# A change to a kernel

A Trainium2 kernel in raw Bass for eight cores. Each change is traced through the code before it is run; then its result is given, and at the end why.

## The inputs

From the reference program:

~~~python
D_MODEL = 1024
BATCH = 16
SEQ = 2048
DEPTH = 2
ATT_WIDTH = D_MODEL // 2
HEAD_DIM = 128
ATT_HEADS = ATT_WIDTH // HEAD_DIM
ROT_DIM = HEAD_DIM // 4
ROPE_THETA = 500000.0
MOBA_BLOCK = 256
MOBA_TOPK = 3
Q_CHUNK = 128
POOL_WIDTH = D_MODEL // 2
POOL_WINDOWS = (2, 4, 8, 16)
POOL_GROUPS = len(POOL_WINDOWS)
POOL_GROUP_W = POOL_WIDTH // POOL_GROUPS
EVEN_IN = 4 * ATT_WIDTH + 2 * POOL_WIDTH
S5_WIDTH = D_MODEL // 2
S5_GROUP_IN = 16
S5_GROUPS = S5_WIDTH // S5_GROUP_IN
S5_STATE = 64
CONV_WIDTH = D_MODEL // 2
CONV_K = 31
ODD_IN = 2 * S5_WIDTH + 3 * CONV_WIDTH
N_EVEN = (DEPTH + 1) // 2
N_ODD = DEPTH // 2
EPS = 1e-6
NEG = -1e30
def setup_inputs(seed: int = 0) -> dict:
    key = jax.random.key(seed)
    ks = jax.random.split(key, 24)
    nrm = jax.random.normal
    f32 = jnp.float32
    D = D_MODEL
    x = nrm(ks[0], (BATCH, SEQ, D), f32)
    pre_norm_g = 1.0 + 0.05 * nrm(ks[1], (DEPTH, D), f32)
    post_norm_g = 1.0 + 0.05 * nrm(ks[2], (DEPTH, D), f32)
    e_w_in = nrm(ks[3], (N_EVEN, D, EVEN_IN), f32) * D ** -0.5
    e_pool_w = nrm(ks[4], (N_EVEN, POOL_GROUPS, POOL_GROUP_W, POOL_GROUP_W), f32) * POOL_GROUP_W ** -0.5
    e_pool_scale = 1.0 + 0.05 * nrm(ks[5], (N_EVEN, POOL_WIDTH), f32)
    e_w_out = nrm(ks[6], (N_EVEN, ATT_WIDTH + POOL_WIDTH, D), f32) * (ATT_WIDTH + POOL_WIDTH) ** -0.5
    o_w_in = nrm(ks[7], (N_ODD, D, ODD_IN), f32) * D ** -0.5
    n_idx = jnp.arange(S5_STATE, dtype=f32)
    o_lam_re = -0.5 + 0.01 * nrm(ks[8], (N_ODD, S5_GROUPS, S5_STATE), f32)
    o_lam_im = math.pi * n_idx[None, None, :] + 0.01 * nrm(ks[9], (N_ODD, S5_GROUPS, S5_STATE), f32)
    o_log_dt = jax.random.uniform(ks[10], (N_ODD, S5_GROUPS), f32, math.log(1e-3), math.log(1e-1))
    o_b_re = nrm(ks[11], (N_ODD, S5_GROUPS, S5_STATE, S5_GROUP_IN), f32) * (2.0 * S5_GROUP_IN) ** -0.5
    o_b_im = nrm(ks[12], (N_ODD, S5_GROUPS, S5_STATE, S5_GROUP_IN), f32) * (2.0 * S5_GROUP_IN) ** -0.5
    o_c_re = nrm(ks[13], (N_ODD, S5_GROUPS, S5_GROUP_IN, S5_STATE), f32) * (2.0 * S5_STATE) ** -0.5
    o_c_im = nrm(ks[14], (N_ODD, S5_GROUPS, S5_GROUP_IN, S5_STATE), f32) * (2.0 * S5_STATE) ** -0.5
    o_d = nrm(ks[15], (N_ODD, S5_WIDTH), f32)
    o_glu_w = nrm(ks[16], (N_ODD, S5_WIDTH, 2 * S5_WIDTH), f32) * S5_WIDTH ** -0.5
    o_glu_b = 0.01 * nrm(ks[17], (N_ODD, 2 * S5_WIDTH), f32)
    o_dw = nrm(ks[18], (N_ODD, CONV_K, CONV_WIDTH), f32) * CONV_K ** -0.5
    o_ln_g = 1.0 + 0.05 * nrm(ks[19], (N_ODD, CONV_WIDTH), f32)
    o_ln_b = 0.01 * nrm(ks[20], (N_ODD, CONV_WIDTH), f32)
    o_pw = nrm(ks[21], (N_ODD, CONV_WIDTH, CONV_WIDTH), f32) * CONV_WIDTH ** -0.5
    o_w_out = nrm(ks[22], (N_ODD, S5_WIDTH + CONV_WIDTH, D), f32) * (S5_WIDTH + CONV_WIDTH) ** -0.5
    return {"x": x, "pre_norm_g": pre_norm_g, "post_norm_g": post_norm_g,
            "e_w_in": e_w_in, "e_pool_w": e_pool_w, "e_pool_scale": e_pool_scale, "e_w_out": e_w_out,
            "o_w_in": o_w_in, "o_lam_re": o_lam_re, "o_lam_im": o_lam_im, "o_log_dt": o_log_dt,
            "o_b_re": o_b_re, "o_b_im": o_b_im, "o_c_re": o_c_re, "o_c_im": o_c_im, "o_d": o_d,
            "o_glu_w": o_glu_w, "o_glu_b": o_glu_b, "o_dw": o_dw, "o_ln_g": o_ln_g, "o_ln_b": o_ln_b,
            "o_pw": o_pw, "o_w_out": o_w_out}
~~~

## The kernel

This version passes the check below. Parts that the changes do not touch are left out, as marked.

~~~python
import math
from contextlib import ExitStack
import numpy as np
import concourse.bass as bass
import concourse.mybir as mybir
from concourse.bass_utils import run_bass_kernel_spmd
F32 = mybir.dt.float32
BF16 = mybir.dt.bfloat16
I32 = mybir.dt.int32
ALU = mybir.AluOpType
AF = mybir.ActivationFunctionType
AX = mybir.AxisListType
# ... lines 13 to 80 left out
def build():
# ... lines 82 to 109 left out
    tab_d = dr("tab_scratch", [16, 128, 2, 256], "Internal")
    cw_d = dr("cw_scratch", [32, 128, 640], "Internal", BF16)
    cd = {k: dr("c_" + k, list(s)) for k, s in CONST_SHAPES.items()}
    with ExitStack() as top:
# ... lines 114 to 135 left out
        Y = sbt(top, "Y", [128, 4096], F32)
        R8t = sbt(top, "R8", [128, 9408], F32)
        R8 = R8t[:, :]
# ... lines 139 to 166 left out
        a_s, a_p, a_pv, a_ln, a_ri, a_ot, a_ga = [sem("a_" + k) for k in ("s", "p", "pv", "ln", "ri", "ot", "ga")]
        o_g, o_mm, o_sq, o_ad, o_rt, o_tm, o_x = [sem("o_" + k) for k in ("g", "mm", "sq", "ad", "rt", "tm", "x")]
        o_xr, o_st = [sem(f"o_xr{i}") for i in range(4)], [sem(f"o_st{i}") for i in range(4)]
        p_ld, p_ld1, p_sc, p_dve, p_pool, p_br, p_wc, p_K, p_wv, p_kmm, p_gtr, p_wr, p_cw, p_tabst, p_blst = [
# ... lines 171 to 204 left out
        def loadl1(e, name, b):
# ... lines 206 to 208 left out
            if name == "glu":
                dst, src = t[:, :, :].rearrange("p k n -> p (k n)").rearrange("p (k n) -> p k n", k=4), o_glu_w
            elif name == "pw":
                dst, src = t[:, 0:4, :], o_pw
            elif name in cols:
                dst, src = t[:], o_w_in[:, cols[name] * 512:(cols[name] + 1) * 512]
            else:
                hf = int(name[2])
                dst, src = t[:], o_w_out[:, hf * 512:(hf + 1) * 512]
            e.dma_start(out=dst, in_=src.rearrange("(k p) n -> p k n", p=128)).then_inc(w_ld[j % 3], 16)
        NP = 80
        def l1_stats(e, j, tt):
# ... lines 221 to 225 left out
            else:
                e.wait_ge(o_x, 16 + tt + 1)
            if tt >= 4:
                e.wait_ge(y_tr, o - 3)
            src = xn[tt % 4] if j else tm[tt % 4]
            e.activation(out=hn[tt % 4], in_=src, func=AF.Square, accum_out=nst[:, c0:c0 + 1]).then_inc(n_sq, 1)
# ... lines 232 to 235 left out
        def l1_scale(e, j, tt):
            e.wait_ge(y_rt, 16 * j + tt + 1)
            src = xn[tt % 4] if j else tm[tt % 4]
            e.scalar_tensor_tensor(out=hn[tt % 4], in0=src, scalar=nst[:, 4 * tt + 2:4 * tt + 3], in1=g1[:], op0=ALU.mult, op1=ALU.mult).then_inc(y_hb, 1)
# ... lines 240 to 294 left out
        def out_store(e, r, tt):
            e.wait_ge(o_x, 16 * r + tt + 1)
# ... lines 297 to 325 left out
        def out_add(e, r, tt):
            e.wait_ge(o_tm, 16 * r + tt + 1)
            e.wait_ge(o_xr[tt % 4], 16 * (4 * r + tt // 4 + 1))
            e.tensor_tensor(out=tm[tt % 4], in0=tm[tt % 4], in1=xr[tt % 4], op=ALU.add).then_inc(o_x, 1)
        def layer0(block):
            scale = 1.0 / math.sqrt(HD)
            items = [(qc, hp, kt) for qc in range(4) for hp in range(2) for kt in range(4 * qc + 4)]
            hf = hT[:, :, :].rearrange("p k t -> p (k t)").bitcast(F32)
            hbf = hb2[:, :].bitcast(F32)
            r8 = Region(R8)
            E, PT = r8.bf("E", 8, 128), [r8.bf(f"PT{i}", 2, 512) for i in range(3)]
            ropeC, Mrow = r8.f("ropeC", SEQ)[0:32, :], r8.bf("Mrow", SEQ)
            selall, stab = r8.f("selall", 8, 4, 32), r8.f("stab", 1024)
            onesm, poolw = r8.bf("onesm", 4, 128), r8.bf("poolw", 4, 128)
            gm, top8 = r8.f("gm", 4, 8, 8), r8.f("top8", 4, 8, 8)
            trineg, p32 = r8.bf("trineg", 128), r8.bf("p32", 128)
            kb32, kbar, kmx, pscale = r8.f("kb32", 4, 8), r8.bf("kbar", 4, 8), r8.f("kmx", 8), r8.f("pscale", 4)
            negmask, biasfix, rcnt = r8.f("negmask", 64), r8.f("biasfix", 64), r8.f("rcnt", 64)
            xs = [xb[:, 0, :], xb[:, 1, :]] + [Y[:, i * 1024:(i + 1) * 1024] for i in range(4)]
            r1 = [Y[0:32, 0:512], Y[0:32, 512:1024]]
            r2 = [Y[0:32, 1024:1536], Y[0:32, 1536:2048]]
            qn = Y[:, 0:2048]
            ub = [Y[:, 0:528], Y[:, 528:1056]]
            lev = [Y[:, 1056:1584], Y[:, 1584:2112]]
            mt = [Y[:, 2112:2368].bitcast(BF16), Y[:, 2368:2624].bitcast(BF16)]
            ev = [Y[:, 2624:3136], Y[:, 3136:3648]]
            sqt = [Y[:, 2624:3136].bitcast(BF16).rearrange("p (h t) -> p h t", h=2), Y[:, 3136:3648].bitcast(BF16).rearrange("p (h t) -> p h t", h=2)]
            ot, rinv = Y[:, 2048:3072].rearrange("p (u q) -> p u q", u=2), Y[:, 3072:3584]
            ropeS = xb[0:32, :, :].rearrange("p a n -> p (a n)")
            wrow = Y[:, 0:640].bitcast(BF16).rearrange("p (g n) -> p g n", g=32)
            cwt = [Y[:, 640 + i * 640:1280 + i * 640].bitcast(BF16).rearrange("p (g n) -> p g n", g=2) for i in range(2)]
            mI = Y[:, 1920:1936]
            su = Region(hf)
            PW, bb, bn = su.f("PW", 2, 16, 16), su.f("bb", 2, 16, 16), su.f("bn", 16, 16)
            crB, ciB, scn = su.f("crB", 16, 16), su.f("ciB", 16, 16), su.f("scn", 2, 256)
            over = su.off
            brep, G, CA = su.f("brep", 2, 4, 128), su.f("G", 2, 4, 128), su.f("CA", 2, 4, 16, 9)
            w1, w2 = su.f("w1", 1024), su.f("w2", 1024)
            Kall = su.bf("Kall", 8, 16, 8)
            su.off = over
            xj, ang, uu, rr = su.f("xj", 16, 16), su.f("ang", 2, 256), su.f("uu", 2, 256), su.f("rr", 2, 256)
            ui = su.f("ui", 2, 256).bitcast(I32)
            mg, h1, h2, brB, biB = [su.f(k, 16, 16) for k in ("mg", "h1", "h2", "brB", "biB")]
            sv = Region(hbf)
            toep = sv.bf("toep", 8, 16, 8)
            lrB, liB, dtB, jtab, dtv, x1, th, nr, den, fr, fi = [sv.f(k, 16) for k in ("lrB", "liB", "dtB", "jtab", "dtv", "x1", "th", "nr", "den", "fr", "fi")]
            q1, q2, mS = sv.f("q1", 2, 16), sv.f("q2", 2, 16), sv.f("mS", 8)
            blq = xb[:, :, :].rearrange("p a n -> p (a n)").bitcast(BF16).rearrange("p (a n) -> p a n", a=4)
            wv4 = blq[:, :, 0:512].rearrange("p a (g r m) -> p a g r m", g=2, r=2)
            wc4 = blq[:, :, 512:1024].rearrange("p a (g r m) -> p a g r m", g=2, r=2)
# ... lines 376 to 385 stand in the diff
            loads3 = ((crB, o_cre_B), (ciB, o_cim_B), (brB, o_bre_B), (biB, o_bim_B))
            W = ["v", "q", "k", "ga", "pu", "gb", "wo0", "wo1"]
            def wtile(name, b):
                return wr[(8 * b + W.index(name)) % 3]
            def w_ready(e, name, b):
                j = 8 * b + W.index(name)
                e.wait_ge(w_ld[j % 3], 16 * (j // 3 + 1))
            def norm_slot(call, tt):
                return tt % 6 if call == 0 else tt % 2
            def norm_used(call, tt):
                return tt // 6 + 1 if call == 0 else 3 + tt // 2 + 1
            @block.vector
            def _(e):
                def scale_rows(call, tt):
                    i, o = norm_slot(call, tt), 16 * call + tt
                    e.wait_ge(n_rt, o + 1)
                    e.scalar_tensor_tensor(out=hb[tt % 2], in0=xs[i], scalar=nst[:, 4 * tt + 2:4 * tt + 3], in1=gt[:], op0=ALU.mult, op1=ALU.mult).then_inc(n_hb, 1)
                def turn(call, tt):
                    e.wait_ge(n_tr, 16 * call + tt + 1)
                    e.tensor_copy(out=hT[:, :, tt * 128:(tt + 1) * 128], in_=psb[:, :].rearrange("p (k t) -> p k t", k=8)).then_inc(n_ht, 1)
                def rope(b):
                    def tail(q):
                        c, r = q % 4, q % 2
                        e.wait_ge(i_rot, 32 * b + q + 1)
                        if q >= 2:
                            e.wait_ge(i_rp, 32 * b + q - 1)
                        e.tensor_tensor(out=r2[r], in0=psf[2 + r][0:32, :], in1=ropeS[:, c * 512:(c + 1) * 512], op=ALU.mult).then_inc(i_r2, 1)
                    e.wait_ge(i_c, 80)
                    e.wait_ge(i_rs, 16 * (b + 1))
                    if b:
                        e.wait_ge(o_x, 16 * b)
                    for q in range(32):
                        c = q % 4
                        if q >= 1:
                            tail(q - 1)
                        e.wait_ge(i_qk, 32 * b + q + 1)
                        if q >= 2:
                            e.wait_ge(i_rp, 32 * b + q - 1)
                        e.tensor_tensor(out=r1[q % 2], in0=psf[4 + (16 + q) % 3][0:32, :], in1=ropeC[:, c * 512:(c + 1) * 512], op=ALU.mult).then_inc(i_dve, 1)
                    tail(31)
                def bounds(b):
                    e.wait_ge(i_rp, 32 * (b + 1))
                    if b:
                        e.wait_ge(a_gt, b)
                    for h in range(4):
                        e.tensor_reduce(out=kb32[:, h, :], in_=qkT[:, 4 + h, :].rearrange("p (n s) -> p n s", s=256), axis=AX.X, op=ALU.add).then_inc(a_kx, 1)
                        e.wait_ge(a_nm, 8 * b + h + 1)
# ... lines 433 to 441 left out
                def choose(b):
# ... lines 443 to 446 left out
                    e.tensor_tensor(out=gm, in0=psf[1][:, 0:256].rearrange("p (h i n) -> p h i n", h=4, i=8),
                                    in1=negmask[:, :].rearrange("p (i n) -> p i n", i=8).unsqueeze(1).broadcast_to([128, 4, 8, 8]), op=ALU.add).then_inc(a_sel, 1)
# ... lines 449 to 453 left out
                    e.tensor_tensor(out=gm, in0=gm, in1=top8[:, :, :, 2:3].broadcast_to([128, 4, 8, 8]), op=ALU.is_ge).then_inc(a_sel, 1)
# ... lines 455 to 457 left out
                    if b == 0:
                        e.wait_ge(p_pool, 1)
                    e.tensor_tensor(out=selall[:, :, :, 0:8].rearrange("p i h n -> p h i n"), in0=gm,
                                    in1=biasfix[:, :].rearrange("p (i n) -> p i n", i=8).unsqueeze(1).broadcast_to([128, 4, 8, 8]), op=ALU.add).then_inc(a_sel, 1)
                def rows(b):
                    e.wait_ge(a_selT, b + 1)
                    e.wait_ge(a_st, 2 * (b + 1))
                    for hf in range(2):
                        e.tensor_tensor(out=Mrow[:, 1024 + hf * 512:1536 + hf * 512], in0=psf[hf][:], in1=stab[:, hf * 512:(hf + 1) * 512], op=ALU.subtract).then_inc(a_mrd, 1)
                def pools(b):
                    ch = 44 * b
                    e.wait_ge(a_mr, b + 1)
                    for q in range(16):
# ... lines 471 to 479 left out
                        src = u
                        for lv in range(g + 1):
                            sh = 1 << lv
                            lo = 2 * sh
                            if lv:
                                e.wait_ge(i_ch, ch)
                            e.tensor_tensor(out=lev[lv % 2][:, lo:528], in0=src[:, lo:528], in1=src[:, lo - sh:528 - sh], op=ALU.add).then_inc(i_ch, 1)
                            ch += 1
                            src = lev[lv % 2]
# ... lines 489 to 492 left out
                        ins = e.scalar_tensor_tensor(out=mi, in0=src[:, 16:528], scalar=1.0 / w, in1=u[:, 16:528], op0=ALU.mult, op1=ALU.subtract)
                        if c == 0:
                            e.tensor_tensor(out=src[:, 0:16], in0=src[:, 16:32], in1=rcnt[:, g * 16:(g + 1) * 16], op=ALU.mult).then_inc(i_ch, 1)
                            ch += 1
                            e.wait_ge(i_ch, ch)
                            ins = e.tensor_tensor(out=mi[:, 0:16], in0=src[:, 0:16], in1=u[:, 16:32], op=ALU.subtract)
# ... lines 499 to 502 left out
                def tt_(o, x, y, op):
                    e.wait_ge(p_dve, n[0])
                    e.tensor_tensor(out=o, in0=x, in1=y, op=op).then_inc(p_dve, 1)
                    n[0] += 1
                def ts_(o, x, sc1, op0):
                    e.wait_ge(p_dve, n[0])
                    e.tensor_scalar(out=o, in0=x, scalar1=sc1, scalar2=None, op0=op0).then_inc(p_dve, 1)
                    n[0] += 1
                def cp_(o, x):
                    e.wait_ge(p_dve, n[0])
                    e.tensor_copy(out=o, in_=x).then_inc(p_dve, 1)
                    n[0] += 1
                def pj(t):
                    return t.unsqueeze(2).broadcast_to([128, 16, 16])
                s3 = scn[:, 0, :].rearrange("p (a j) -> p a j", a=16)
                c3 = scn[:, 1, :].rearrange("p (a j) -> p a j", a=16)
                def setup_angles():
                    e.wait_ge(p_ld, 16 * 9)
                    e.wait_ge(p_sc, 2)
                    tt_(x1, lrB, dtv, ALU.mult)
                    tt_(th, liB, dtv, ALU.mult)
                    jb = jtab.unsqueeze(1).broadcast_to([128, 16, 16])
                    tt_(xj, pj(x1), jb, ALU.mult)
                    at["xj"] = n[0]
                    tt_(ang[:, 0, :].rearrange("p (a j) -> p a j", a=16), pj(th), jb, ALU.mult)
                    ts_(ang[:, 1, :], ang[:, 0, :], math.pi / 2, ALU.add)
                    ts_(uu, ang, 1.0 / (2 * math.pi), ALU.mult)
                    cp_(ui, uu)
                    cp_(uu, ui)
                    e.wait_ge(p_dve, n[0])
                    e.scalar_tensor_tensor(out=rr, in0=uu, scalar=-2 * math.pi, in1=ang, op0=ALU.mult, op1=ALU.add).then_inc(p_dve, 1)
                    n[0] += 1
                    at["rr"] = n[0]
                    tt_(q1[:, 0, :], lrB, lrB, ALU.mult)
                    tt_(q1[:, 1, :], liB, liB, ALU.mult)
                    tt_(den, q1[:, 0, :], q1[:, 1, :], ALU.add)
                    e.wait_ge(p_dve, n[0])
                    e.reciprocal(out=den, in_=den).then_inc(p_dve, 1)
                    n[0] += 1
                def setup_input():
                    e.wait_ge(p_sc, 4)
                    e.wait_ge(p_ld1, 64)
                    tt_(PW[:, 0, :, :], mg, c3, ALU.mult)
                    tt_(PW[:, 1, :, :], mg, s3, ALU.mult)
                    cp_(rho[:], mg[:, :, 15])
                    ar, ai = PW[:, 0, :, 6], PW[:, 1, :, 6]
                    ts_(nr, ar, -1.0, ALU.add)
                    tt_(q1[:, 0, :], nr, lrB, ALU.mult)
                    tt_(q1[:, 1, :], ai, liB, ALU.mult)
                    tt_(q2[:, 0, :], ai, lrB, ALU.mult)
                    tt_(q2[:, 1, :], nr, liB, ALU.mult)
                    tt_(fr, q1[:, 0, :], q1[:, 1, :], ALU.add)
                    tt_(fr, fr, den, ALU.mult)
                    tt_(fi, q2[:, 0, :], q2[:, 1, :], ALU.subtract)
                    tt_(fi, fi, den, ALU.mult)
                    tt_(h1, brB, pj(fr), ALU.mult)
                    tt_(h2, biB, pj(fi), ALU.mult)
                    tt_(bb[:, 0, :, :], h1, h2, ALU.subtract)
                    tt_(h1, biB, pj(fr), ALU.mult)
                    tt_(h2, brB, pj(fi), ALU.mult)
                    tt_(bb[:, 1, :, :], h1, h2, ALU.add)
                    ts_(bn, bb[:, 1, :, :], -1.0, ALU.mult)
                    at["bb"] = n[0]
                def prod(dst_r, dst_i, xr_, xi, q, j0, nj):
                    A_ = slice(4 * q, 4 * q + 4)
                    w1_, w2_ = [w[:, 0:64 * nj].rearrange("p (a i j) -> p a i j", a=4, i=16) for w in (w1, w2)]
                    pr = PW[:, 0, A_, j0:j0 + nj].unsqueeze(2).broadcast_to([128, 4, 16, nj])
                    pi_ = PW[:, 1, A_, j0:j0 + nj].unsqueeze(2).broadcast_to([128, 4, 16, nj])
                    br = xr_[:, A_, :].unsqueeze(3).broadcast_to([128, 4, 16, nj])
                    bi = xi[:, A_, :].unsqueeze(3).broadcast_to([128, 4, 16, nj])
                    tt_(w1_, br, pr, ALU.mult)
                    tt_(w2_, bi, pi_, ALU.mult)
                    tt_(dst_r, w1_, w2_, ALU.subtract)
                    tt_(w1_, br, pi_, ALU.mult)
                    tt_(w2_, bi, pr, ALU.mult)
                    tt_(dst_i, w1_, w2_, ALU.add)
                def setup_ca(q):
                    if q:
                        e.wait_ge(p_kmm, 2 * q)
                        e.wait_ge(p_wc, 4 * q)
                    prod(CA[:, 0], CA[:, 1], crB, ciB, q, 7, 9)
                    at["ca", q] = n[0]
                def setup_g(q):
                    if q:
                        e.wait_ge(p_gtr, 2 * q)
# ... lines 588 to 622 stand in the diff
                        e.wait_ge(p_blst, 32 * q)
                    ts_(toep, Kall, mS[:, 0:1], ALU.mult)
                    for s in range(1, 8):
                        e.wait_ge(p_dve, n[0])
                        e.scalar_tensor_tensor(out=toep[:, :, :, s:8], in0=Kall[:, :, :, 0:8 - s], scalar=mS[:, s:s + 1], in1=toep[:, :, :, s:8],
                                               op0=ALU.mult, op1=ALU.add).then_inc(p_dve, 1)
                        n[0] += 1
                    at["T", q] = n[0]
                def setup_dve():
                    setup_angles()
                    setup_input()
                    for q in range(4):
                        setup_ca(q)
# ... lines 636 to 642 stand in the diff
                        qc, hp, kt = items[n]
                        pi = 2 * qc + hp
                        if n % 5 == 2:
                            scale_rows(1, n // 5)
                        if kt == 4 * qc + 3:
                            e.wait_ge(a_pv, n + 1)
                            e.wait_ge(*((a_ga, 2 * pi) if pi else (i_gp, 16)))
                            for u in range(2):
                                e.tensor_tensor(out=ot[:, u, :], in0=psf[4 + u][:], in1=gaT[:, 2 * hp + u, qc * 512:(qc + 1) * 512], op=ALU.mult).then_inc(a_ot, 1)
                        if n % 5 == 4:
                            turn(1, n // 5)
                def output(b):
                    if b == 0:
                        e.wait_ge(o_g, 16)
                    else:
                        e.wait_ge(y_g, 16)
                        e.wait_ge(p_tabst, 64)
                    e.wait_ge(a_ga, 16 * (b + 1))
                    for tt in range(16):
                        out_scale(e, b, tt)
                        if b == 1:
                            if tt >= 3:
                                l1_ht(e, 0, tt - 3)
                            if tt >= 1:
                                l1_scale(e, 0, tt - 1)
                    if b == 1:
                        l1_ht(e, 0, 13)
                        l1_scale(e, 0, 15)
                        l1_ht(e, 0, 14)
                        l1_ht(e, 0, 15)
                e.wait_ge(s_const, 16)
                e.tensor_copy(out=identb[:], in_=identf[:]).then_inc(s_const, 1)
                e.wait_ge(n_g, 16)
                for tt in range(16):
                    scale_rows(0, tt)
                    if tt:
                        turn(0, tt - 1)
                turn(0, 15)
                for b in range(NB):
                    rope(b)
                    bounds(b)
                    choose(b)
                    pools(b)
                    if b == 0:
                        attend()
                    else:
                        setup_dve()
                    output(b)
            @block.sync
            def _(e):
                e.dma_start(out=identf[:], in_=cd["ident"][:, :]).then_inc(s_const, 16)
                e.dma_start(out=gt[:], in_=pre_g[0:1, :].partition_broadcast(128)).then_inc(n_g, 16)
                def xload(call, tt):
                    i = norm_slot(call, tt)
                    e.dma_start(out=xs[i], in_=x_d[call, tt * 128:(tt + 1) * 128, :]).then_inc(nx_ld[i], 16)
                def rope_s():
                    e.dma_start(out=ropeS, in_=cd["ropeS"][:, :]).then_inc(i_rs, 16)
                for tt in range(16):
                    if tt == 2:
                        w_ready(e, "v", 0)
                    elif tt >= 6:
                        e.wait_ge(n_hb, tt - 5)
                    xload(0, tt)
                    if tt == 5:
                        e.dma_start(out=ropeC, in_=cd["ropeC"][:, :]).then_inc(i_c, 16)
                        e.dma_start(out=pscale, in_=e_pool_scale[:, :]).then_inc(i_c, 16)
                        e.dma_start(out=rcnt, in_=cd["rcnt"][:, :]).then_inc(i_c, 16)
                        e.dma_start(out=negmask, in_=cd["negmask"][:, :]).then_inc(i_c, 16)
                        e.dma_start(out=biasfix, in_=cd["biasfix"][:, :]).then_inc(i_c, 16)
                e.wait_ge(n_hb, 16)
                rope_s()
                e.wait_ge(i_r2, 32)
                def cwstore(n):
                    e.wait_ge(p_cw, 2 * n + 2)
                    e.dma_start(out=cw_d[2 * n:2 * n + 2].rearrange("g p n -> p g n"), in_=cwt[n % 2]).then_inc(p_cwst[n % 2], 16)
                for tt in range(16):
                    if tt >= 2:
                        e.wait_ge(n_hb, 16 + tt - 1)
                    xload(1, tt)
                    if tt >= 3:
                        cwstore(tt - 3)
                for n in range(13, 16):
                    cwstore(n)
                e.wait_ge(n_hb, 32)
                rope_s()
                e.dma_start(out=gt[:], in_=post_g[0:1, :].partition_broadcast(128)).then_inc(o_g, 16)
                e.wait_ge(i_gb, 16)
                for i in range(2):
                    e.wait_ge(p_cwst[i], 16 * 8)
                e.wait_ge(a_pv, NP)
                e.wait_ge(n_tr, 32)
                for dst, src in loads:
                    e.dma_start(out=dst, in_=src[:, :]).then_inc(p_ld, 16)
                residuals(e, 0)
                for dst, src in ((dS, o_dS), (glub, o_glub), (lng, o_lng), (lnb, o_lnb)):
                    e.dma_start(out=dst[:], in_=src[:, :]).then_inc(p_ld, 16)
                e.wait_ge(i_mm, 192)
                for dst, src in loads3:
                    e.dma_start(out=dst, in_=src[:, :, :]).then_inc(p_ld1, 16)
# ... lines 742 to 755 stand in the diff
                residuals(e, 1)
            @block.gpsimd
            def _(e):
                cols = {"v": 2, "q": 0, "k": 1, "ga": 3, "pu": 4, "gb": 5}
                def loadw(name, b):
                    j = order.index((0, name, b))
                    if name in cols:
                        src = e_w_in[:, cols[name] * 512:(cols[name] + 1) * 512]
                    else:
                        hf = int(name[2])
                        src = e_w_out[:, hf * 512:(hf + 1) * 512]
                    e.dma_start(out=wr[j % 3][:], in_=src.rearrange("(k p) n -> p k n", p=128)).then_inc(w_ld[j % 3], 16)
                loadw("v", 0)
                e.wait_ge(n_hb, 8)
                loadw("q", 0)
                e.dma_start(out=onesb[:], in_=cd["ones"][:, :]).then_inc(a_cp, 16)
                e.dma_start(out=p32, in_=cd["p32"][:, :]).then_inc(i_cp, 16)
                e.wait_ge(n_hb, 13)
                loadw("k", 0)
                e.memset(selall, 0.0).then_inc(p_pool, 1)
                e.dma_start(out=onesm, in_=cd["onesm"][:, :, :]).then_inc(a_cp, 16)
                e.dma_start(out=poolw, in_=e_pool_w.rearrange("g c d -> c g d")).then_inc(a_cp, 16)
                e.dma_start(out=trineg, in_=cd["trineg"][:, :]).then_inc(a_cp, 16)
                e.dma_start(out=E, in_=cd["esel"][:, :, :]).then_inc(a_cp, 16)
                for b in range(NB):
                    mm = 96 * b
                    for q in range(32):
                        j, c, r = q // 4, q % 4, q % 2
                        e.wait_ge(i_r2, 32 * b + q + 1)
                        e.tensor_tensor(out=qkT[0:32, j, c * 512:(c + 1) * 512], in0=r1[r], in1=r2[r], op=ALU.add).then_inc(i_rp, 1)
                        if q == 0:
                            e.wait_ge(i_mm, mm + 16)
                            loadw("ga", b)
                        elif q == 16:
                            e.wait_ge(i_mm, mm + 32)
                            loadw("pu", b)
                    e.wait_ge(i_mm, mm + 48)
                    loadw("gb", b)
                    e.wait_ge(i_mm, mm + 64)
                    loadw("wo0", b)
                    for q in range(16):
                        g, c = pool_at[q]
                        if q == 15:
                            e.wait_ge(i_mm, mm + 96)
                            loadw("wo1", b)
                        e.wait_ge(i_gb, 16 * b + q + 1)
                        x = gbT[:, g, c * 512:(c + 1) * 512]
                        e.tensor_tensor(out=x, in0=ev[q % 2], in1=x, op=ALU.mult).then_inc(i_gp, 1)
                    if b + 1 < NB:
                        loadw("v", b + 1)
                    if b == 0:
                        e.wait_ge(i_gb, 16)
                        e.dma_start(out=wrow, in_=o_wrow[:, :, :]).then_inc(p_wr, 16)
                        e.dma_start(out=mI, in_=cd["maskI"][:, :]).then_inc(p_wr, 16)
                    else:
                        loadl1(e, "su", 0)
# ... lines 812 to 817 stand in the diff
                        g = [gaT[:, 2 * hp + u, qc * 512:(qc + 1) * 512] for u in range(2)]
# ... lines 819 to 831 stand in the diff
                            for _ in range((2, 4, 4, 8, 8, 6, 0, 0)[pi]):
                                n = cg // 2
                                if n >= 2:
                                    e.wait_ge(p_cwst[n % 2], 16 * (n // 2))
                                e.tensor_tensor(out=cwt[n % 2][:, cg % 2, :].rearrange("p (d i r) -> p d i r", d=5, i=16),
                                                in0=wrow[:, cg, :].rearrange("p (d r) -> p d r", d=5).unsqueeze(2).broadcast_to([128, 5, 16, 8]),
                                                in1=mI.unsqueeze(1).unsqueeze(3).broadcast_to([128, 5, 16, 8]), op=ALU.mult).then_inc(p_cw, 1)
                                cg += 1
                    for tt in range(16):
                        out_add(e, b, tt)
                    if b + 1 < NB:
                        e.wait_ge(o_mm, 16 * (b + 1))
                        loadw("q", b + 1)
                        loadw("k", b + 1)
            @block.tensor
            def _(e):
                def tr(call, tt):
                    e.wait_ge(n_hb, 16 * call + tt + 1)
                    if call + tt == 0:
                        e.wait_ge(s_const, 17)
                    if call or tt:
                        e.wait_ge(n_ht, 16 * call + tt)
                    for k in range(8):
                        ins = e.transpose(out=psb[:, k * 128:(k + 1) * 128], in_=hb[tt % 2][:, k * 128:(k + 1) * 128], identity=identb[:])
                    ins.then_inc(n_tr, 1)
                def group(b, n, name, q):
                    p = n - 3
                    if p < 0:
                        if b:
                            e.wait_ge(o_tm, 16 * b - 1)
                    elif p < 16:
                        e.wait_ge(i_act, 64 * b + p + 1)
                    elif p < 48:
                        e.wait_ge(i_dve, 32 * b + p - 15)
                    else:
                        e.wait_ge(i_act, 64 * b + 16 + p - 47)
                    w, m, c = wtile(name, b), q // 4, q % 4
                    for k in range(8):
                        if name == "v":
                            ins = e.matmul(psf[4 + n % 3][:], lhsT=hT[:, k, q * 128:(q + 1) * 128], rhs=w[:, k, :], start=(k == 0), stop=(k == 7))
                        else:
                            ins = e.matmul(psf[4 + n % 3][:], lhsT=w[:, k, m * 128:(m + 1) * 128], rhs=hT[:, k, c * 512:(c + 1) * 512],
                                           start=(k == 0), stop=(k == 7))
                    ins.then_inc(i_mm, 1)
                def rot(b, q):
                    j, c = q // 4, q % 4
                    e.wait_ge(i_qk, 32 * b + q + 1)
                    if q >= 2:
# ... lines 880 to 959 left out
                def setup_pe(n):
# ... lines 961 to 963 left out
                    if st < 2:
                        gi = st
                        if gi == 0:
                            e.wait_ge(p_dve, at["ca", q])
# ... lines 968 to 980 left out
                    else:
                        h2_ = st - 2
                        if h2_ == 0:
                            e.wait_ge(p_dve, at["G", q])
# ... lines 985 to 991 left out
                def attend(b):
# ... lines 993 to 1012 left out
                    def values(n):
                        qc, hp, kt = items[n]
                        pi = 2 * qc + hp
# ... lines 1016 to 1018 left out
                        if first and pi:
                            e.wait_ge(a_ln, 8 * b + pi)
# ... lines 1021 to 1023 left out
                        for u in range(2):
                            if first and pi:
                                e.wait_ge(a_ot, 16 * b + 2 * (pi - 1) + u + 1)
# ... lines 1027 to 1076 left out
            def _(e):
# ... lines 1078 to 1091 left out
                def project(b):
# ... lines 1093 to 1123 left out
                    e.activation(out=stab, in_=qn[:, 1024:2048], func=AF.Sqrt).then_inc(a_st, 1)
# ... lines 1125 to 1143 left out
                def setup_act(n):
# ... lines 1145 to 1148 left out
                    elif n == 4:
                        e.wait_ge(p_dve, at["xj"])
                        e.activation(out=mg, in_=xj, func=AF.Exp).then_inc(p_sc, 1)
                    elif n == 8:
                        e.wait_ge(p_dve, at["rr"])
# ... lines 1154 to 1157 left out
                    if st == 0:
                        e.wait_ge(p_dve, at["bb"])
                        if q:
                            e.wait_ge(p_kmm, 2 * q)
                        for ri, src in ((0, bb[:, 0, 4 * q:4 * q + 4, :]), (1, bn[:, 4 * q:4 * q + 4, :])):
                            e.activation(out=brep[:, ri].rearrange("p a (i s) -> p a i s", s=8),
                                         in_=src.unsqueeze(3).broadcast_to([128, 4, 16, 8]), func=AF.Copy).then_inc(p_br, 1)
                    elif st == 1:
                        e.wait_ge(p_dve, at["ca", q])
                        e.wait_ge(p_pool, 3)
# ... lines 1168 to 1174 left out
                    elif st < 4:
                        gi = st - 2
                        e.wait_ge(p_kmm, 2 * q + gi + 1)
                        if q:
                            e.wait_ge(p_dve, at["T", q - 1])
# ... lines 1180 to 1187 left out
                def attend(b):
                    oi = NP * b
                    def sums(pi):
                        e.wait_ge(a_pv, oi + [n for n in range(NP) if 2 * items[n][0] + items[n][1] == pi][-1] + 1)
                        e.wait_ge(*((a_ga, 16 * b + 2 * pi) if pi else (i_gp, 16 * (b + 1))))
                        e.activation(out=rinv, in_=psf[6][:], func=AF.Ln).then_inc(a_ln, 1)
                        if b:
                            for u in range(2):
                                e.activation(out=ot[:, u, :], in_=psf[4 + u][:], func=AF.Copy).then_inc(a_ot, 1)
                    def inverse(pi):
                        e.wait_ge(a_ln, 8 * b + pi + 1)
                        e.activation(out=rinv, in_=rinv, func=AF.Exp, scale=-1.0).then_inc(a_ri, 1)
                    if b:
                        e.wait_ge(o_x, 16 * b)
                    for n in range(NP):
                        qc, hp, kt = items[n]
                        pi = 2 * qc + hp
# ... lines 1205 to 1210 left out
                        if pi and kt == 0:
                            sums(pi - 1)
                        elif pi and kt == 1:
                            inverse(pi - 1)
# ... lines 1215 to 1235 left out
        def layer1(block):
# ... lines 1237 to 1239 left out
            r8 = Region(R8)
            tab = [r8.f("tab", 2, 256) for i in range(4)]
# ... lines 1242 to 1259 left out
            u1 = [gu[:, i * 1024:(i + 1) * 1024].bitcast(F32) for i in range(4)] + [t.rearrange("p r k -> p (r k)") for t in tab]
# ... lines 1261 to 1266 left out
            def gluw(b, lo, hi):
                return w1tile("glu", b)[:, :, :].rearrange("p k n -> p (k n)").rearrange("p (k n) -> p k n", k=4)[:, :, lo:hi]
# ... lines 1269 to 1277 left out
            def _(e):
# ... lines 1279 to 1286 left out
                def tbload(b, p):
# ... lines 1288 to 1292 left out
                    e.dma_start(out=tab[p % 4], in_=tab_d[p]).then_inc(tb_ld[p % 4], 16)
# ... lines 1294 to 1372 left out
            def _(e):
                def back(b, p):
                    i, o = p % 2, 32 * b + 2 * p
                    tc = tab[p % 4][:, 0:1, :].broadcast_to([128, 2, 256])
                    ts_ = tab[p % 4][:, 1:2, :].broadcast_to([128, 2, 256])
# ... lines 1378 to 1385 left out
                    e.tensor_tensor(out=X[i][:, 0, 1:257], in0=Q1[:, 0, :], in1=Q2[:, 1, :], op=ALU.subtract).then_inc(s_x, 1)
                    e.tensor_tensor(out=X[i][:, 1, 1:257], in0=Q1[:, 1, :], in1=Q2[:, 0, :], op=ALU.add).then_inc(s_x, 1)
                e.wait_ge(o_mm, 32)
                load_halves(e, 0)
                for b in range(NB):
# ... lines 1391 to 1410 left out
                    def center(n):
# ... lines 1412 to 1418 left out
                        e.tensor_tensor(out=u1[n % NU], in0=c16[:, ct, c * 512:(c + 1) * 512], in1=mean[:, c, :], op=ALU.subtract).then_inc(c_lv, 1)
# ... lines 1420 to 1643 left out
            def _(e):
# ... lines 1645 to 1649 left out
                def scan(b, p):
                    i, o = p % 2, 32 * b + 2 * p
                    v = psf[i][:, :].rearrange("p (r k) -> p r k", r=2)
                    tc = tab[p % 4][:, 0:1, :].broadcast_to([128, 2, 256])
                    ts_ = tab[p % 4][:, 1:2, :].broadcast_to([128, 2, 256])
# ... lines 1655 to 1661 left out
                    e.tensor_tensor(out=R[i][:, 0, :], in0=P1[:, 0, :], in1=P2[:, 1, :], op=ALU.add).then_inc(s_r, 1)
                    e.tensor_tensor(out=R[i][:, 1, :], in0=P1[:, 1, :], in1=P2[:, 0, :], op=ALU.subtract).then_inc(s_r, 1)
                    for ri in range(2):
                        e.wait_ge(s_r, o + ri + 1)
                        e.tensor_tensor_scan(out=R[i][:, ri, :], data0=rho[:, p:p + 1].broadcast_to([128, 256]), data1=R[i][:, ri, :],
                                             initial=0.0, op0=ALU.mult, op1=ALU.add).then_inc(s_z, 1)
                def skip(b, p):
                    e.wait_ge(s_y, 16 * b + p + 1)
                    for gi in range(2):
                        g = 2 * p + gi
                        e.scalar_tensor_tensor(out=U[:, g, :], in0=U[:, g, :], scalar=dS[:, g:g + 1], in1=psf[2 + p % 2][:, gi * 256:(gi + 1) * 256],
                                               op0=ALU.mult, op1=ALU.add).then_inc(s_d, 1)
                def variance(b, c):
# ... lines 1675 to 1678 left out
                    e.tensor_tensor(out=m2[:, c, :], in0=psf[(4, 2)[c % 2]][:], in1=m2[:, c, :], op=ALU.subtract).then_inc(c_dv, 1)
# ... lines 1680 to 1684 left out
                for b in range(NB):
# ... lines 1686 to 1698 left out
                    for n in range(16):
# ... lines 1700 to 1703 left out
                        e.scalar_tensor_tensor(out=tgf[n % 2], in0=psf[n % 2][:], scalar=glub[:, mt:mt + 1], in1=sgf[n % 2],
                                               op0=ALU.add, op1=ALU.mult).then_inc(s_tg, 1)
# ... lines 1706 to 1786 left out
~~~

## The check

Each version is built for the chip and then run in the instruction-level simulator with its race detector on. The run must end, and the outputs must be finite and agree with the reference within bounds. A version can fail by a data race, a semaphore race, a deadlock, NaN or inf, wrong values, a read of memory that it has not written, or a refusal by the build. The simulator fills memory that was never written with NaN and refuses most reads of bytes that still belong to an earlier tile.

## Change 1, to the kernel above

~~~diff
--- before.py
+++ after.py
@@ -376,10 +376,11 @@
             base = Y[:, 3584:4096].rearrange("p (a r k) -> p a r k", a=16, r=2)
             tabq = Y[:, 0:2048].rearrange("p (a r k) -> p a r k", a=4, r=2)
             psbF = psb[:, :].bitcast(F32)
+            pw1, pw2 = R8[:, 3072:4096], stab
             pool_at = [(3 - q % 4, q // 4) for q in range(16)]
             halo = Y[:, 3648:3712].rearrange("p (g t) -> p g t", g=4)
             at = {}
-            s0 = (20, 40, 55, 70)
+            s0 = (20, 35, 48, 60)
             at_pe = {s0[q] + 3 * st: (q, st) for q in range(4) for st in range(4)}
             at_act = {min(s0[q] + (-1, 0, 2, 5, 8, 11)[st], NP - 1): (q, st) for q in range(4) for st in range(6)}
             loads = ((lrB, o_lamre_B), (liB, o_lamim_B), (dtB, o_dt_B), (jtab, cd["jtab"]), (mS, cd["maskS"]))
@@ -588,35 +589,19 @@
                     prod(G[:, 0].rearrange("p a (i s) -> p a i s", s=8), G[:, 1].rearrange("p a (i s) -> p a i s", s=8),
                          bb[:, 0, :, :], bb[:, 1, :, :], q, 0, 8)
                     at["G", q] = n[0]
-                def double(t, lo, w, np_):
-                    k0, t_ = t
-                    A4 = w1[:, 0:np_ * 2 * w].rearrange("p (a r k) -> p a r k", a=np_, r=2)
-                    B4 = w2[:, 0:np_ * 2 * w].rearrange("p (a r k) -> p a r k", a=np_, r=2)
-                    src = t_[:, :, :, 1 - k0:w + 1 - k0]
-                    ec = t_[:, :, 0:1, lo - k0:lo + 1 - k0].broadcast_to([128, np_, 2, w])
-                    es_ = t_[:, :, 1:2, lo - k0:lo + 1 - k0].broadcast_to([128, np_, 2, w])
-                    tt_(A4, src, ec, ALU.mult)
-                    tt_(B4, src, es_, ALU.mult)
-                    tt_(t_[:, :, 0, lo + 1 - k0:lo + 1 + w - k0], A4[:, :, 0, :], B4[:, :, 1, :], ALU.subtract)
-                    tt_(t_[:, :, 1, lo + 1 - k0:lo + 1 + w - k0], A4[:, :, 1, :], B4[:, :, 0, :], ALU.add)
                 def setup_turns():
                     cp_(base[:, :, 0, 0], c3[:, :, 15])
                     cp_(base[:, :, 1, 0], s3[:, :, 15])
                     for m in range(4):
-                        double((1, base), 1 << m, 1 << m, 16)
-                def setup_rotations(q):
-                    if q:
-                        e.wait_ge(p_tabst, 16 * q)
-                    else:
-                        e.wait_ge(o_x, 16)
-                    e.wait_ge(p_dve, n[0])
-                    e.memset(tabq[:, :, 0, 0:1], 1.0).then_inc(p_dve, 1)
-                    e.memset(tabq[:, :, 1, 0:1], 0.0).then_inc(p_dve, 1)
-                    n[0] += 2
-                    cp_(tabq[:, :, :, 1:17], base[:, 4 * q:4 * q + 4])
-                    for m in range(4, 8):
-                        double((0, tabq), 1 << m, min(1 << m, 255 - (1 << m)), 4)
-                    at["tab", q] = n[0]
+                        w = 1 << m
+                        A4, B4 = [t[:, 0:32 * w].rearrange("p (a r k) -> p a r k", a=16, r=2) for t in (w1, w2)]
+                        ec = base[:, :, 0:1, w - 1:w].broadcast_to([128, 16, 2, w])
+                        es_ = base[:, :, 1:2, w - 1:w].broadcast_to([128, 16, 2, w])
+                        tt_(A4, base[:, :, :, 0:w], ec, ALU.mult)
+                        tt_(B4, base[:, :, :, 0:w], es_, ALU.mult)
+                        tt_(base[:, :, 0, w:2 * w], A4[:, :, 0, :], B4[:, :, 1, :], ALU.subtract)
+                        tt_(base[:, :, 1, w:2 * w], A4[:, :, 1, :], B4[:, :, 0, :], ALU.add)
+                    at["base"] = n[0]
                 def setup_toeplitz(q):
                     e.wait_ge(p_K, 2 * q + 2)
                     if q:
@@ -636,7 +621,6 @@
                         setup_g(q)
                         if q == 0:
                             setup_turns()
-                        setup_rotations(q)
                         setup_toeplitz(q)
                 def attend():
                     for n in range(NP):
@@ -742,14 +726,14 @@
                 e.wait_ge(i_r2, 64)
                 e.dma_start(out=g1[:], in_=pre_g[1:2, :].partition_broadcast(128)).then_inc(y_g, 16)
                 for q in range(4):
-                    e.wait_ge(p_dve, at["tab", q])
-                    e.dma_start(out=tab_d[4 * q:4 * q + 4].rearrange("a p r k -> p a r k"), in_=tabq).then_inc(p_tabst, 16)
                     e.wait_ge(p_dve, at["T", q])
                     e.dma_start(out=blob_d[4 * q:4 * q + 4, :, 1024:1280].rearrange("a p (g n) -> p a g n", g=2),
                                 in_=toep[:, :, :, :].rearrange("p (a g) i r -> p a g (i r)", g=2)).then_inc(p_blst, 16)
                     e.wait_ge(p_wc, 4 * q + 4)
                     e.wait_ge(p_wv, 4 * q + 4)
                     e.dma_start(out=blob_d[4 * q:4 * q + 4, :, 0:1024].rearrange("a p n -> p a n"), in_=blq).then_inc(p_blst, 16)
+                    e.wait_ge(p_pool, 3 + 2 * (4 + q) + 19 * (q + 1))
+                    e.dma_start(out=tab_d[4 * q:4 * q + 4].rearrange("a p r k -> p a r k"), in_=tabq).then_inc(p_tabst, 16)
                 e.wait_ge(i_gb, 32)
                 e.wait_ge(p_tabst, 64)
                 e.wait_ge(a_pv, 2 * NP)
@@ -812,6 +796,27 @@
                         e.wait_ge(i_r2, 64)
                         e.memset(wv4, 0.0).then_inc(p_pool, 1)
                         e.memset(wc4, 0.0).then_inc(p_pool, 1)
+                    n = [3]
+                    def own(ins):
+                        ins.then_inc(p_pool, 1)
+                        n[0] += 1
+                    def rotations(q):
+                        e.wait_ge(*((p_tabst, 16 * q) if q else (p_dve, at["base"])))
+                        if q == 0:
+                            e.wait_ge(o_x, 16)
+                        own(e.memset(tabq[:, :, 0, 0:1], 1.0))
+                        own(e.memset(tabq[:, :, 1, 0:1], 0.0))
+                        own(e.tensor_copy(out=tabq[:, :, :, 1:17], in_=base[:, 4 * q:4 * q + 4]))
+                        for m in range(4, 8):
+                            lo = 1 << m
+                            w = min(lo, 255 - lo)
+                            A4, B4 = [t[:, 0:8 * w].rearrange("p (a r k) -> p a r k", a=4, r=2) for t in (pw1, pw2)]
+                            e.wait_ge(p_pool, n[0])
+                            own(e.tensor_tensor(out=A4, in0=tabq[:, :, :, 1:w + 1], in1=tabq[:, :, 0:1, lo:lo + 1].broadcast_to([128, 4, 2, w]), op=ALU.mult))
+                            own(e.tensor_tensor(out=B4, in0=tabq[:, :, :, 1:w + 1], in1=tabq[:, :, 1:2, lo:lo + 1].broadcast_to([128, 4, 2, w]), op=ALU.mult))
+                            e.wait_ge(p_pool, n[0])
+                            own(e.tensor_tensor(out=tabq[:, :, 0, lo + 1:lo + 1 + w], in0=A4[:, :, 0, :], in1=B4[:, :, 1, :], op=ALU.subtract))
+                            own(e.tensor_tensor(out=tabq[:, :, 1, lo + 1:lo + 1 + w], in0=A4[:, :, 1, :], in1=B4[:, :, 0, :], op=ALU.add))
                     cg = 0
                     for pi in range(8):
                         qc, hp = pi // 2, pi % 2
@@ -819,13 +824,15 @@
                         if b:
                             for u in range(2):
                                 e.wait_ge(a_ot, 16 + 2 * pi + u + 1)
-                                e.tensor_tensor(out=ot[:, u, :], in0=ot[:, u, :], in1=g[u], op=ALU.mult).then_inc(p_pool, 1)
+                                own(e.tensor_tensor(out=ot[:, u, :], in0=ot[:, u, :], in1=g[u], op=ALU.mult))
                         e.wait_ge(a_ri, 8 * b + pi + 1)
                         for u in range(2):
                             e.wait_ge(a_ot, 16 * b + 2 * pi + u + 1)
                             if b:
-                                e.wait_ge(p_pool, 3 + 2 * pi + u + 1)
+                                e.wait_ge(p_pool, n[0] - 1 + u)
                             e.tensor_tensor(out=g[u], in0=ot[:, u, :], in1=rinv, op=ALU.mult).then_inc(a_ga, 1)
+                        if b and 3 <= pi <= 6:
+                            rotations(pi - 3)
                         if b == 0:
                             if pi == 0:
                                 e.wait_ge(p_wr, 32)
~~~

### Trace

1. Hunks in order.
 - Names and schedule: adds `pw1 = R8[:, 3072:4096]` and `pw2 = stab`; `s0` changes from (20, 40, 55, 70) to (20, 35, 48, 60), which feeds the dicts `at_pe` and `at_act`.
 - Vector: `double` and `setup_rotations` go; `setup_turns` is inlined on `base`, `w1`, `w2` and sets `at["base"]`.
 - `setup_dve`: the call to `setup_rotations(q)` goes.
 - Sync: the `tabq` store moves to the end of each q and waits on `p_pool`.
 - Pool: gains `n`, `own`, `rotations(q)`, writing `tabq`, `pw1`, `pw2` and incrementing `p_pool`.
 - Pool attend loop: gating goes through `own`, its wait becomes `n[0] - 1 + u`, and `rotations(pi - 3)` runs for pi 3 to 6 when b is 1.

2. Bytes of `pw1` and `pw2`. In `r8`, `E` takes floats 0:512, the three `PT` take 512:2048, `ropeC` 2048:4096, `Mrow` 4096:5120, `selall` 5120:6144, `stab` 6144:7168. So `pw1` is the upper half of `ropeC`, and `pw2` is all of `stab`. The largest use is m=7: w = min(128, 127) = 127, 8·127 = 1016 of 1024 floats, which fits. Both operands are SBUF fp32, legal on Pool.

3. Are `ropeC` or `stab` still being read when Pool overwrites them? Batch 1's last `ropeC` read is `r1` at q=31, ahead of `tail(31)` on Vector's FIFO; Pool waits for `i_r2` 64, and then for `p_dve` at `at["base"]`, far later on that queue. The printed reader of `stab` is `rows`, also on Vector. Its call is left out, but `pools` waits for `a_mr` at b+1 and precedes `setup_dve`. No printed read of either follows.

4. `tabq` is Y 0:2048, under `r1`, `r2`, `qn`, `ub`, `lev`. Vector's uses in `pools(1)` precede `setup_turns`, and `rotations(0)` waits for `at["base"]`. Pool's own reads of `r1`/`r2` are covered as well: Vector waits for `i_rp` 64 in `bounds(1)`, ahead of `at["base"]`, for which `rotations(0)` waits. `o_x` 16 is kept. Later q wait for `p_tabst` at 16·q before reusing the buffer. `base` (Y 3584:4096) is read until `rotations(3)`; Vector's `output(1)` waits for `p_tabst` 64, so its writes come afterwards.

5. Recurrence and the waits inside it. m=4: sources 1:17, factor at 16, results 17:33. m=7: sources 1:128, factor at 128, results 129:256. Old `double` with k0=0 gave the same indices; the inlined base loop reads 0:w with factor w-1 and writes w:2w, as k0=1 did. Each m waits `p_pool` at `n[0]` before the products and again before the sum and difference, so scratch reuse and the read of the previous results are covered by completion counts.

6. Python name `n` on Pool. For b=0 the inner loop does `n = cg // 2`, turning the shared cell into an int. Does `own` then fail? It is called only when b is 1, and `n = [3]` is executed again at the start of that trip. The count 3 is `selall` plus `wv4` plus `wc4`.

7. `p_pool` values. At pi=0 the two gatings bring 4 and 5; the waits are n[0]-1+u = 4 and 5. Each rotation adds 3 + 4·4 = 19. After `rotations(0)` at pi=3: 3+8+19 = 30, and Sync's 3+2·4+19 is 30. After q=3 at pi=6: 3+14+76 = 93, matching 3+2·7+19·4. These agree.

8. Removed Vector waits: `o_x` 16 already holds from `rope(1)`, and `p_tabst` guarded `tabq`, which Vector no longer touches. `toep` keeps `p_blst` at 32·q.

9. Can Sync's wait on Pool form a cycle? `rotations(0)` needs `a_ri` for pi=3. Pairs end after 4, 8, 16, 24, 36, 48, 64, 80 items, so `inverse(3)` is at n=25, `inverse(4)` at 37, `inverse(5)` at 49 and `inverse(6)` at 65. These precede or lie among the setup steps of the next q: 34 to 46, 47 onward, 59 onward. Whether ScalarE's early q+1 steps wait for `p_blst` is in lines left out, so that coupling is not settled here.

10. The schedule dicts. `at_pe` with s0 + 0, 3, 6, 9: 20, 23, 26, 29; 35, 38, 41, 44; 48, 51, 54, 57; 60, 63, 66, 69. All 16 keys differ.

11. `at_act` with offsets -1, 0, 2, 5, 8, 11:
 - q=0: 19, 20, 22, 25, 28, 31.
 - q=1: 34, 35, 37, 40, 43, 46.
 - q=2: 47, 48, 50, 53, 56, 59.
 - q=3: 59, 60, 62, 65, 68, 71.
 Key 59 appears twice: 48+11 for (2, 5) and 60-1 for (3, 0). The comprehension iterates q outermost, so the later entry stays and `at_act[59]` is (3, 0). Step (2, 5) is gone; 23 entries remain. With the old s0, q=2 ended at 66 and q=3 began at 69 and ended at min(81, 79) = 79, with no repeat.

12. What does st=5 do? Its body is left out. The printed branches of `setup_act` are st 0 (`p_br`), st 1 (waits `at["ca", q]` and `p_pool` 3, before the `wc` data) and `elif st < 4` with `p_kmm`, matching Vector's `p_K` at 2q+2. Stages 4 and 5 therefore match the two PE stages on `G` and the `wv` half of the blob. Sync demands `p_wv` at 4q+4, four per q, which fits two stages of two.

13. Consequence in counts. q=0 and q=1 give 8; q=2 gives only its st 4, reaching 10. Sync at q=2 waits for `p_wv` 12, which could be met only by q=3's st 4. If that step waits for q=2's blob store, everything stops there, since the store is behind this same wait. If it does not, `p_wv` ends at 14 at most and Sync at q=3 needs 16, which no increment reaches. Then `p_tabst` stops at 48 at most, and Vector's `e.wait_ge(p_tabst, 64)` in `output(1)` never passes; the kernel cannot end. PE's reuse of the PSUM that st 5 would evacuate may stall earlier still.

14. Weighing. The Pool rotation work closes on counts and bytes. The lost dictionary entry is fixed at build time and present on every schedule; its effect is a missing pair of `p_wv` increments. A race on the blob buffer in the window before the stall is possible only if ScalarE's q=3 step has no wait for q=2's store. The forecast is a deadlock, with Sync on `p_wv` and Vector behind it on `p_tabst`.

Verdict before the run: it deadlocks (chance of passing: 3 in 100).

### Result

The version deadlocked.

~~~text
DeadlockException: Deadlock detected!
simulate(): machine quiescent with 5 timeline(s) still parked — deadlock:
  Core 0: ACT waits for SP, SP waits for ACT.
  Core 0: ACT is stuck at I-9602 (EventSemaphore, just before kernel.py:1180): p_blst (Sem185) is 80 and must be >= 96. SP I-1774 (DMACopy, kernel.py:734) would add 16, but comes 1 instruction after I-1773, where SP is stuck; 2 more instructions would add to it.
  Core 0: SP is stuck at I-1773 (EventSemaphore, just before kernel.py:734): p_wv (Sem179) is 10 and must be >= 12. ACT I-9645 (Activation, kernel.py:1193) would add 1, but comes 43 instructions after I-9602, where ACT is stuck; 3 more instructions would add to it.
  Core 0: PE is stuck at I-7249 (EventSemaphore, just before kernel.py:985): p_wv (Sem179) is 10 and must be >= 12. ACT I-9645 (Activation, kernel.py:1193) would add 1, but comes 43 instructions after I-9602, where ACT is stuck; 3 more instructions would add to it.
  Core 0: PL is stuck at I-2372 (EventSemaphore, just before kernel.py:827): a_ot (Sem154) is 28 and must be >= 29. ACT I-9625 (Activation, kernel.py:1203) would add 1, but comes 23 instructions after I-9602, where ACT is stuck; 3 more instructions would add to it.
  Core 0: DVE is stuck at I-1441 (EventSemaphore, just before kernel.py:510): p_K (Sem178) is 6 and must be >= 8. ACT I-9615 (Activation, kernel.py:1187) would add 1, but comes 13 instructions after I-9602, where ACT is stuck; 1 more instruction would add to it.
~~~

## Trying a fix

Steps 11 to 13 found this. `p_wv` stays at 10 where SP needs 12, and SP's store holds `p_blst` at 80 where ACT needs 96. A repair must give 24 distinct `at_act` keys; moving only q=3 from 60 to 61 keeps the earlier schedule.

~~~diff
--- before.py
+++ after.py
@@ -381,5 +381,5 @@
             halo = Y[:, 3648:3712].rearrange("p (g t) -> p g t", g=4)
             at = {}
-            s0 = (20, 35, 48, 60)
+            s0 = (20, 35, 48, 61)
             at_pe = {s0[q] + 3 * st: (q, st) for q in range(4) for st in range(4)}
             at_act = {min(s0[q] + (-1, 0, 2, 5, 8, 11)[st], NP - 1): (q, st) for q in range(4) for st in range(6)}
~~~

The q=3 keys become 60, 61, 63, 66, 69 and 72, so 59 keeps (2, 5) and all 24 entries survive; `p_wv` can reach 12 and then 16. PE's keys 61, 64, 67 and 70 stay distinct. The spacing of 13 equals that of q=1 and q=2, which the run got through. The remaining risks are the pair boundary at item 64, left-out waits, and a race in the unrun tail, above all the last rotations on Pool. Chance of passing: 88 in 100.

The patched version passed the check.

The pass confirms that giving q=3 its own ScalarE keys restores the lost step, and that the Pool rotations hold values and order through the end. It does not test other spacings, and the patched version was not run on a chip. This cures the fault and gives up one item of the earlier start for q=3. `min(..., NP - 1)` hides the same slip: `s0[3]` above 70 would make two keys 79.

## Why change 1 failed

A dict comprehension keeps only the last value for a repeated key, and does so silently. The ScalarE offsets run from -1 to 11, so two neighbouring starts exactly 12 apart always share a key. The old starts lay 20, 15 and 15 apart, which kept the groups clear of each other.

A chip would hang too: the dropped step is never in the program, and the Trainium skill's page "Debugging Trainium Hangs" lists unsatisfiable semaphore waits as a cause (not run).

The trace in hindsight. The forecast of a deadlock was right. Steps 11 and 13 decided it, and their counts of 23 entries and of `p_wv` reaching only 10 at q=2 hold.

One step is false. Step 14 puts "Vector behind it on `p_tabst`", but DVE is parked on `p_K` in the q=3 Toeplitz step, before `output(1)`.

The result settles step 13's open condition: ScalarE does wait for q=2's store, likely already in st 1, ahead of the st 4 named there. It also settles that PE stalls. Step 12's reading of st 4 and st 5 and step 9's doubt rested on left-out lines; the counts bear out step 12, and the patched version shows no such cycle as step 9 feared.

To carry over. When start offsets feeding a dict comprehension of scheduled steps are moved closer, list every generated key for all groups: a repeated key silently drops a step together with its semaphore increments.
